# A change to a kernel

A Trainium2 kernel in raw Bass. Each change is traced through the code before it is run; then its result is given, and at the end why.

## The inputs

From the reference program:

~~~python
D_MODEL = 2048
BATCH = 1
SEQ = 256
DEPTH = 2
N_A_LAYERS = DEPTH // 2
N_B_LAYERS = DEPTH - N_A_LAYERS
MLA_HEADS = 16
Q_LORA = 512
KV_LORA = 512
QK_NOPE = 128
QK_ROPE = 64
QK_HEAD = QK_NOPE + QK_ROPE
V_HEAD = 128
MLA_WIDTH = MLA_HEADS * V_HEAD
A_IN_COLS = Q_LORA + KV_LORA + QK_ROPE + MLA_WIDTH
ROPE_THETA = 10000.0
Q_BLOCK = 128
DIL_GROUPS = ((128, 1), (512, 4), (2048, 16))
N_GROUPS = 3
DIL_HEADS = 16
DIL_HEAD_DIM = 128
DIL_WIDTH = DIL_HEADS * DIL_HEAD_DIM
B_Q_COLS = N_GROUPS * DIL_WIDTH
B_IN_COLS = B_Q_COLS + DIL_WIDTH
KV_SHARED_COLS = 2 * N_GROUPS * DIL_WIDTH
LOOKBACK = 128
BAND_BLK = 128
ALIBI_MAX = 8.0
EPS = 1e-6
NEG_INF = -1e30
kernel_name = "yoco_mla_dilated_alibi_hybrid"
_drawn_inputs = setup_inputs
def setup_inputs(seed: int = 0) -> dict:
    key = jax.random.key(seed)
    ks = jax.random.split(key, 20)
    f32 = jnp.float32
    def w(k, shape, fan_in):
        return jax.random.normal(k, shape, f32) * (fan_in ** -0.5)
    def gain(k, shape):
        return 1.0 + 0.02 * jax.random.normal(k, shape, f32)
    nA, nB = N_A_LAYERS, N_B_LAYERS
    return {
        "x": jax.random.normal(ks[0], (BATCH, SEQ, D_MODEL), f32),
        "a_ln": gain(ks[1], (nA, D_MODEL)),
        "a_w_in": w(ks[2], (nA, D_MODEL, A_IN_COLS), D_MODEL),
        "a_ln_q": gain(ks[3], (nA, Q_LORA)),
        "a_w_q_up": w(ks[4], (nA, Q_LORA, MLA_HEADS * QK_HEAD), Q_LORA),
        "a_ln_kv": gain(ks[5], (nA, KV_LORA)),
        "a_w_kv_up": w(ks[6], (nA, KV_LORA, MLA_HEADS * (QK_NOPE + V_HEAD)), KV_LORA),
        "a_q_norm": gain(ks[7], (nA, QK_HEAD)),
        "a_k_norm": gain(ks[8], (nA, QK_HEAD)),
        "a_w_o": w(ks[9], (nA, MLA_WIDTH, D_MODEL), MLA_WIDTH),
        "kv_ln": gain(ks[10], (D_MODEL,)),
        "kv_w": w(ks[11], (D_MODEL, KV_SHARED_COLS), D_MODEL),
        "kv_k_norm": gain(ks[12], (N_GROUPS, DIL_HEAD_DIM)),
        "b_ln": gain(ks[13], (nB, D_MODEL)),
        "b_w_in": w(ks[14], (nB, D_MODEL, B_IN_COLS), D_MODEL),
        "b_q_norm": gain(ks[15], (nB, N_GROUPS, DIL_HEAD_DIM)),
        "b_w_o": w(ks[16], (nB, DIL_WIDTH, D_MODEL), DIL_WIDTH),
    }
def setup_inputs(seed=0):
    import zlib
    import numpy as np
    out = dict(_drawn_inputs(seed))
    spreads = {}
    factors = {'a_ln': 8.0,
     'a_ln_q': 8.0,
     'a_ln_kv': 8.0,
     'a_q_norm': 8.0,
     'a_k_norm': 8.0,
     'kv_ln': 8.0,
     'kv_k_norm': 8.0,
     'b_ln': 8.0,
     'b_q_norm': 8.0}
    for name, (base, spread) in spreads.items():
        noise = np.random.default_rng([zlib.crc32(name.encode()), seed]).standard_normal(out[name].shape)
        drawn = base * np.exp(spread * noise) if base else spread * noise
        out[name] = __import__('jax').numpy.asarray(drawn.astype(out[name].dtype))
    for name, factor in factors.items():
        out[name] = (out[name] * factor).astype(out[name].dtype)
    return out
~~~

## The kernel

This version passes the check below. Parts that the changes do not touch are left out, as marked.

~~~python
from contextlib import ExitStack
import numpy as np
import concourse.bass as bass
from concourse import mybir
F32 = mybir.dt.float32
F32R = mybir.dt.float32r
ALU = mybir.AluOpType
ACT = mybir.ActivationFunctionType
AX_X = mybir.AxisListType.X
P = 128
SEQ = 256
D = 2048
KC = D // P
TILES = SEQ // P
HEADS = 16
PAIRS = HEADS // 2
LORA = 512
LC = LORA // P
ROPE = 64
# ... lines 20 to 25 left out
STEP = 2 * 512
MLA_STEPS = 8
Q_STEP = 2 * 384
B_STEPS = 40
OUT_STEPS = 32
IN_STEPS = 2 * 8 + 1
MLA_0 = IN_STEPS
OUT_A_0 = MLA_0 + MLA_STEPS * PAIRS
B_0 = OUT_A_0 + OUT_STEPS
# ... lines 35 to 41 left out
OUT_FILLS = 4
# ... lines 43 to 70 left out
N_GAINS = _at
# ... lines 72 to 81 left out
def build_program(nc, xT, identity, consts, alibis, gains, w_in, w_pe, w_kv, w_gate, w_q, w_out_a, w_b, w_out_b, outT):
    ctx = ExitStack()
    with ctx:
        def sb(name, shape, dt=F32):
            return ctx.enter_context(nc.sbuf_tensor(name, shape, dt))
        def sem(name):
            return ctx.enter_context(nc.semaphore(name))
# ... lines 89 to 92 left out
        res = sb("res", [P, KC, SEQ])
        xa = split_pair("xa", [P, KC, SEQ])
        xb = split_pair("xb", [P, KC, SEQ])
        lat = tuple(x[:, 0:2 * LC].rearrange("p (w c) k -> p w c k", w=2) for x in xb)
        oT = split_pair("oT", [P, KC, SEQ])
        ident = sb("ident", [P, P])
        phase = sb("phase", [P, N_PHASE])
        gain = sb("gain", [P, N_GAINS])
        k_per = sb("k_per", [P, TILES, ROPE])
        pe_sq = sb("pe_sq", [P, TILES, ROPE])
        pe_ss = sb("pe_ss", [P, TILES])
# ... lines 104 to 107 left out
        rows = sb("rows", [P, 2, TILES, 512])
        prob = sb("prob", [P, 2, 512])
        probT = sb("probT", [P, 512])
        og = sb("og", [P, 2, P])
        ones = sb("ones", [P, 1])
# ... lines 113 to 125 left out
        acc = ctx.enter_context(nc.psum_tensor("acc", [P, 2, TILES, 512], F32))
        score = ctx.enter_context(nc.psum_tensor("score", [P, 512], F32))
        turn = ctx.enter_context(nc.psum_tensor("turn", [P, 512], F32))
        pv_bank = ctx.enter_context(nc.psum_tensor("pv_bank", [P, 512], F32))
        og_bank = ctx.enter_context(nc.psum_tensor("og_bank", [P, 512], F32))
        pv = pv_bank[:, 0:P]
        ogT = og_bank[:, 0:P]
        x_sum = [bank[:, P:P + 1] for bank in (pv_bank, og_bank)]
# ... lines 134 to 144 left out
        rot, rot_a, rot_b = (cst(n).rearrange("p (t u d) -> p t u d", t=TILES, u=2)
                             for n in ("rot", "rot_a", "rot_b"))
# ... lines 147 to 152 stand in the diff
        lo_ready = [sem("lo_dve"), sem("lo_pool")]
        lat_hi = sem("lat_hi")
        x_hi = sem("x_hi")
        o_hi = sem("o_hi")
        slot_used = sem("slot_used")
        set_up = sem("set_up")
# ... lines 159 to 164 stand in the diff
        r_half_ready = sem("r_half_ready")
        h_ready = sem("h_ready")
# ... lines 167 to 170 left out
        rms_ready = sem("rms_ready")
        rows_ready = sem("rows_ready")
# ... lines 173 to 178 stand in the diff
        pe_squares = sem("pe_squares")
        v_act = sem("v_act")
# ... lines 181 to 193 left out
        o_ready = sem("o_ready")
        mask_begun = sem("mask_begun")
# ... lines 196 to 201 stand in the diff
            return n // 2 + 1 if isinstance(n, int) else n[0] * (n[1] // 2) + (static_n // 2 + 1)
# ... lines 203 to 210 stand in the diff
                    if isinstance(n, int):
                        sp.wait_ge(lo_ready[n % 2], (n - RING) // 2 + 1)
                    else:
# ... lines 214 to 223 stand in the diff
            load(16, 16, w_pe, KC * ROPE)
            with sp.Fori(0, PAIRS) as i:
                for k in range(2):
                    load((i, MLA_STEPS), MLA_0 + k, w_kv[i, k], STEP)
                for k in range(4):
                    load((i, MLA_STEPS), MLA_0 + 2 + k, w_gate[i, k], STEP)
# ... lines 230 to 240 left out
            for j in range(OUT_FILLS):
                sp.wait_ge(h_ready, OUT_FILLS + j + 1)
                sp.dma_start(outT[:, 4 * j:4 * j + 4], res[:, 4 * j:4 * j + 4]).then_inc(stored, 16)
            sp.wait_ge(stored, 16 * OUT_FILLS)
        @block.gpsimd
        def _(pool):
            nc.gpsimd.memset(mhalf[:], -0.5).then_inc(set_up, 1)
            nc.gpsimd.memset(ones[:], 1.0).then_inc(set_up, 1)
            nc.gpsimd.memset(half[:], 0.5).then_inc(set_up, 1)
            pool.wait_ge(set_up, 3)
            def lows(n, static_n, width=STEP):
                if static_n % 2 == 0:
                    return
                s = static_n % RING
                pool.wait_ge(hi_ready, step_count(n, static_n) + 1)
                nc.gpsimd.tensor_tensor(w[1][:, s, 0:width], raw[:, s, 0:width], w[0][:, s, 0:width].bitcast(F32),
                                        ALU.subtract).then_inc(lo_ready[1], 1)
            def stream_rms(g):
                pool.wait_ge(x_mean, g + 1)
                nc.gpsimd.tensor_tensor(r[:], x_ms[:], mhalf[:, 0:TILES], ALU.pow).then_inc(r_ready, 1)
            def chain(c, width, times_r):
                pool.wait_ge(means, c + 1)
                if not times_r:
                    nc.gpsimd.tensor_tensor(rms[:, 0:width], ms[:, 0:width], mhalf[:, 0:width], ALU.pow)\
                        .then_inc(rms_ready, 1)
                    return
                nc.gpsimd.tensor_tensor(root[:, 0:width], ms[:, 0:width], mhalf[:, 0:width], ALU.pow)\
                    .then_inc(pool_step, 1)
                pool.wait_ge(pool_step, c + 1 if times_r == "in" else c - (B_CHAIN_0 - 3))
                u = width // TILES
                nc.gpsimd.tensor_tensor(rms[:, 0:width].rearrange("p (t u) -> p t u", t=TILES),
# ... lines 272 to 286 stand in the diff
                        chain(i * 2 + MLA_CHAIN_0, 2 * TILES, None)
                    if s == 7:
                        chain(i * 2 + (MLA_CHAIN_0 + 1), 2 * TILES, None)
# ... lines 290 to 306 stand in the diff
                nc.gpsimd.tensor_tensor(phase[:], phase[:], half[:].broadcast_to([P, N_PHASE]), ALU.mult)\
                    .then_inc(alibi_ready, 1)
# ... lines 309 to 314 left out
        def _(act):
            def highs(n, static_n, width=STEP, count=2):
                for k in range(count):
                    m = n + k if isinstance(n, int) else n
                    sn = static_n + k
                    s = sn % RING
                    if sn >= RING:
                        act.wait_ge(slot_used, step_count(m, sn) - (RING - 1))
                    if isinstance(m, int):
                        act.wait_ge(raw_full[s], 16 * (m // RING + 1))
                    else:
# ... lines 326 to 333 stand in the diff
                nc.scalar.activation(r_half[:], r[:], ACT.Copy, scale=0.5).then_inc(r_half_ready, 1)
            def chain_squares(c, buf, steps, pair, width, by_tile):
                act.wait_ge(slot_used, steps)
                if by_tile:
                    for t in range(TILES):
                        last = nc.scalar.activation(rows[:, buf, t, 0:width], acc[:, pair, t, 0:width], ACT.Square,
                                                    scale=r[:, t:t + 1])
                else:
                    last = nc.scalar.activation(rows[:, buf, :, 0:width], acc[:, pair, :, 0:width], ACT.Square)
                last.then_inc(squares, 1)
            def turned(rnd, dst, width, g=None):
                act.wait_ge(turn_full, rnd + 1)
                if g is None:
                    last = nc.scalar.activation(dst, turn[:, 0:width], ACT.Copy)
# ... lines 348 to 361 stand in the diff
                                     bias=top_neg[:, u:u + 1], accum_out=den[:, u:u + 1])\
                    .then_inc(prob_ready, 1)
            def unit_turned(rnd, u, width):
                turned(rnd, probT[:, 0:width], width)
            def unit_store(U, i, u):
                act.wait_ge(og_turned, U + 1)
                act.sem_inc(store_begun, 1)
# ... lines 369 to 399 stand in the diff
                    last = nc.scalar.activation(gate[:, par, t], acc[:, pair, t, 0:2 * P], ACT.Tanh,
                                                scale=r_half[:, t:t + 1])
                last.then_inc(gate_tanh, 1)
            def mla_keys(i, par):
                pair = (par + MLA_FILL_0) % 2
                chain_squares(i * 2 + MLA_CHAIN_0, MLA_CHAIN_0 % 2, i * MLA_STEPS + (MLA_0 + 2), pair, 2 * P, False)
                nc.scalar.activation(v[:, par * 512:par * 512 + 512].rearrange("p (t d) -> p t d", t=TILES),
                                     acc[:, pair, :, 2 * P:4 * P], ACT.Copy).then_inc(v_act, 1)
            def mla_turned(dst, par, rnd, g, rope_bank):
                base = par * 768
                act.wait_ge(turn_full, rnd + 1)
                nc.scalar.activation(dst[:, base:base + 512], turn[:], ACT.Copy, scale=g)
                nc.scalar.activation(dst[:, base + 512:base + 768], rope_bank[:, P:P + SEQ], ACT.Copy)\
                    .then_inc(turn_read, 1)
# ... lines 414 to 441 left out
            for k in range(OUT_STEPS):
                if k == 2:
                    mla_turned(qT, 1, mla_round(PAIRS, 0), gn("q_nope"), pv_bank)
                mla_attend(PAIRS, k, 2)
# ... lines 446 to 454 stand in the diff
                return i * B_STEPS + (B_0 + 2 * (s0 + steps)), (B_FILL_0 + f) % 2
# ... lines 456 to 464 stand in the diff
                        unit_store(U + (s - 3), i - 1, s - 3)
                    if attend and 1 <= s < 5:
                        unit_turned(b_round(i, s - 1), s - 1, 512)
                    if attend and s < 4:
# ... lines 469 to 490 left out
                    if s == 15:
                        n, pair = b_fill(i, V12)
                        act.wait_ge(slot_used, n)
                        nc.scalar.activation(v[:, 256:768], acc[:, pair, 0], ACT.Copy, scale=r[:, 0:1])\
                            .then_inc(v_act, 1)
                    if s == 17:
                        n, pair = b_fill(i, Q2)
                        chain_squares(i * 4 + (B_CHAIN_0 + 3), 1, n, pair, 256, True)
                    if s == 19:
# ... lines 500 to 506 stand in the diff
                b_pair(i, True)
            U = (PAIRS - 1) * UNITS + B_UNIT_0
# ... lines 509 to 519 left out
        def _(dve):
            def lows(n, static_n, width=STEP):
                if static_n % 2:
                    return
                s = static_n % RING
                dve.wait_ge(hi_ready, step_count(n, static_n) + 1)
                nc.vector.tensor_tensor(w[1][:, s, 0:width], raw[:, s, 0:width], w[0][:, s, 0:width].bitcast(F32),
                                        ALU.subtract).then_inc(lo_ready[0], 1)
            def scaled_stream(dst, ln, j, k):
                nc.vector.tensor_tensor(
                    dst[0][:, 4 * j:4 * j + 4], res[:, 4 * j:4 * j + 4],
                    gn(ln)[:, 4 * j:4 * j + 4].rearrange("p (c k) -> p c k", k=1).broadcast_to([P, 4, SEQ]), ALU.mult)\
                    .then_inc(x_hi, 1)
                dve.wait_ge(x_hi, k + 1)
                for c in range(4 * j, 4 * j + 4):
                    last = nc.vector.scalar_tensor_tensor(out=dst[1][:, c], in0=res[:, c], scalar=gn(ln)[:, c:c + 1],
# ... lines 536 to 559 stand in the diff
            def chain_sums(c, buf, units, span):
                dve.wait_ge(squares, c + 1)
                n = TILES * units
                nc.vector.tensor_reduce(ss[:, 0, 0:n].rearrange("p (t u) -> p t u", t=TILES),
                                        rows[:, buf, :, 0:units * span].rearrange("p t (u d) -> p t u d", u=units),
                                        AX_X, ALU.add).then_inc(sums, 1)
                dve.wait_ge(sums, c + 1)
                nc.vector.tensor_scalar(ms[:, 0:n], ss[:, 0, 0:n], 1.0 / span, EPS, ALU.mult, ALU.add)\
                    .then_inc(means, 1)
# ... lines 569 to 577 left out
            def unit_mask(U, u, bias, width, iteration=None):
# ... lines 579 to 582 left out
                nc.vector.tensor_tensor_reduce(out=prob[:, u % 2, 0:width], in0=score[:, 0:width], in1=bias,
                                               scale=1.0, scalar=-3e38, op0=ALU.add, op1=ALU.max,
                                               accum_out=top[:, u:u + 1]).then_inc(mask_done, 1)
# ... lines 586 to 591 left out
            def unit_out(U, u, g, gates_so_far):
# ... lines 593 to 598 left out
                nc.vector.scalar_tensor_tensor(out=og[:, u % 2], in0=pv, scalar=den_inv[:, u:u + 1], in1=g,
                                               op0=ALU.mult, op1=ALU.mult).then_inc(og_ready, 1)
            def gates(k, dst, pair):
                dve.wait_ge(gate_tanh, k + 1)
                nc.vector.scalar_tensor_tensor(out=dst, in0=dst, scalar=1.0, in1=acc[:, pair, :, 0:256],
                                               op0=ALU.add, op1=ALU.mult).then_inc(gate_step, 1)
                dve.wait_ge(gate_step, k + 1)
# ... lines 606 to 619 stand in the diff
            dve.wait_ge(tables, 3)
            for m2, name in enumerate(("q_rope", "k_rope")):
# ... lines 622 to 628 left out
            def rotate(which, src, dst, units, step):
# ... lines 630 to 633 left out
                nc.vector.tensor_tensor(a[:, :, :, 0:HALF], lo, table(0), ALU.mult)
                nc.vector.tensor_tensor(b[:, :, :, 0:HALF], hi, table(3), ALU.mult)
                nc.vector.tensor_tensor(a[:, :, :, HALF:ROPE], hi, table(2), ALU.mult)
                nc.vector.tensor_tensor(b[:, :, :, HALF:ROPE], lo, table(1), ALU.mult).then_inc(rot_step, 1)
                dve.wait_ge(rot_step, step + 1)
# ... lines 639 to 666 stand in the diff
                nc.vector.tensor_reduce(ss[:, 0, 0:4].rearrange("p (t u) -> p t u", t=TILES),
                                        rows[:, MLA_CHAIN_0 % 2, :, 0:256].rearrange("p t (u d) -> p t u d", u=2),
                                        AX_X, ALU.add).then_inc(sums, 1)
                dve.wait_ge(sums, c + 1)
                nc.vector.tensor_tensor(ss[:, 1, 0:4].rearrange("p (t u) -> p t u", t=TILES),
                                        ss[:, 0, 0:4].rearrange("p (t u) -> p t u", t=TILES),
                                        pe_ss[:].rearrange("p (t u) -> p t u", u=1).broadcast_to([P, TILES, 2]),
                                        ALU.add).then_inc(pe_sums, 1)
# ... lines 675 to 677 left out
            def mla_query_sums(i):
# ... lines 679 to 682 left out
                nc.vector.tensor_reduce(ss[:, 0, 4:8].rearrange("p (t u) -> p t u", t=TILES),
                                        rows[:, (MLA_CHAIN_0 + 1) % 2, :, 256:384].rearrange("p t (u d) -> p t u d", u=2),
                                        AX_X, ALU.add).then_inc(sums, 1)
                dve.wait_ge(sums, c + 1)
                nc.vector.tensor_tensor(ss[:, 1, 0:4], ss[:, 0, 0:4], ss[:, 0, 4:8], ALU.add).then_inc(pe_sums, 1)
# ... lines 688 to 690 left out
            def mla_key_rows(i, par):
# ... lines 692 to 694 left out
                nc.vector.tensor_tensor(rows[:, buf, :, 256:384].rearrange("p t (u d) -> p t u d", u=2),
                                        k_per[:].rearrange("p t (u d) -> p t u d", u=1)
                                        .broadcast_to([P, TILES, 2, ROPE]),
                                        rms_of(2, ROPE), ALU.mult).then_inc(rows_ready, 1)
            def mla_query_rows(i, par):
                c, pair, buf = i * 2 + (MLA_CHAIN_0 + 1), (par + MLA_FILL_0 + 2) % 2, (MLA_CHAIN_0 + 1) % 2
                chain_rows(c, buf, pair, 2, P)
                nc.vector.tensor_tensor(rot, acc[:, pair, :, 256:384].rearrange("p t (u d) -> p t u d", u=2),
                                        rms_of(2, ROPE), ALU.mult).then_inc(rot_step, 1)
# ... lines 704 to 739 left out
            def add_stream(j, step_0, fill_0, h_0):
                dve.wait_ge(slot_used, step_0 + OUT_FILL_END[j] + 1)
                nc.vector.tensor_tensor(res[:, 4 * j:4 * j + 4].rearrange("p (a b) k -> p a b k", a=2),
                                        acc[:, (fill_0 + j) % 2].rearrange("p a (b k) -> p a b k", b=2),
                                        res[:, 4 * j:4 * j + 4].rearrange("p (a b) k -> p a b k", a=2), ALU.add)\
                    .then_inc(h_ready, 1)
                dve.wait_ge(h_ready, h_0 + j + 1)
            for k in range(OUT_STEPS):
                if k == 0:
                    mla_query_rows(PAIRS - 1, 1)
                mla_attend(PAIRS, 0, k, 2)
                if k in OUT_FILL_END:
# ... lines 752 to 757 stand in the diff
                lows(OUT_A_0 + 4 + k, OUT_A_0 + 4 + k)
            def b_unit(i, s, U):
# ... lines 760 to 767 left out
                    unit_mask(U + s, s, alibi[:, s // 2, s % 2], 512, iteration=i - 1)
            def b_pair(i, attend):
# ... lines 770 to 776 stand in the diff
                    for k, (f, at, units) in enumerate(((Q01, 3, 4), (K01, 7, 4), (K2V0, 11, 2), (Q2, 17, 2))):
                        c, pair = i * 4 + (B_CHAIN_0 + k), (B_FILL_0 + f) % 2
                        if s == at:
                            chain_sums(c, (B_CHAIN_0 + k) % 2, units, P)
                        if s == at + 1:
                            if f == K2V0:
                                dve.wait_ge(v_act, i * 2 + (PAIRS + 1))
                            chain_rows(c, (B_CHAIN_0 + k) % 2, pair, units, P).then_inc(rows_ready, 1)
                    if s == 15:
                        dve.wait_ge(slot_used, i * B_STEPS + (B_0 + 32))
                        nc.vector.tensor_scalar(v[:, 768 + 256:2 * 768], acc[:, (B_FILL_0 + V12) % 2, 1], r[:, 1:2],
                                                None, ALU.mult).then_inc(v_dve, 1)
# ... lines 789 to 802 left out
        def _(pe):
            def use_step(n, static_n):
                pe.wait_ge(lo_ready[static_n % 2], half_count(n, static_n))
                return static_n % RING
            def three(out, x, y, start, stop, **more):
                for k, (a, b) in enumerate(((0, 0), (0, 1), (1, 0))):
                    last = nc.tensor.matmul(out, x(a), y(b), start=start and k == 0, stop=stop and k == 2, **more)
                return last
            def project(n, static_n, count, pair, x, chunk_0, chunks, width, start, stop):
                for m in range(count):
                    slot = use_step(n + m if isinstance(n, int) else n, static_n + m)
                    for k in range(chunks):
                        first, final = m == 0 and k == 0, m == count - 1 and k == chunks - 1
                        for t in range(TILES):
                            last = three(acc[:, pair, t, 0:width],
                                         lambda a: x[a][:, chunk_0 + m * chunks + k, t * P:(t + 1) * P],
# ... lines 819 to 830 stand in the diff
                    pe.wait_ge(turn_read, rnd)
                for src, col in blocks:
                    last = nc.tensor.transpose(turn[:, col:col + P], src, ident[:])
                last.then_inc(turn_full, 1)
# ... lines 835 to 837 left out
            def unit_pv(U, u, rnd, values):
                pe.wait_ge(turn_read, rnd + 1)
# ... lines 840 to 845 left out
            def unit_turn_out(U, u):
                pe.wait_ge(og_ready, U + 1)
                if u:
# ... lines 849 to 872 stand in the diff
                pe.wait_ge(turn_read, rnd)
                for h in range(2):
                    for t in range(TILES):
                        nc.tensor.transpose(turn[:, h * SEQ + t * P:h * SEQ + (t + 1) * P],
                                            rows[:, buf, t, h * P:(h + 1) * P], ident[:])
# ... lines 878 to 880 left out
                last.then_inc(turn_full, 1)
# ... lines 882 to 894 left out
            def mla_attend(i, par, s, later):
                for pair, back, stage, u in mla_units(i, s, later):
# ... lines 897 to 904 left out
                    if stage == 0:
                        if u == 0:
                            pe.wait_ge(turn_read, mla_round(i, 1))
# ... lines 908 to 910 left out
            def mla_pair(i, par, later):
                n = (i, MLA_STEPS)
                fill = par + MLA_FILL_0
                for s in range(MLA_STEPS):
                    if s == 0:
                        if later:
                            pe.wait_ge(gate_done, i)
                        else:
                            pe.wait_ge(rows_ready, 2)
# ... lines 920 to 928 stand in the diff
                    if s < 2:
                        project(n, MLA_0 + s, 1, fill % 2, latents[1], 2 * s, 2, 512, s == 0, s == 1)
                    elif s < 6:
                        project(n, MLA_0 + s, 1, (fill + 1) % 2, xa, 4 * (s - 2), 4, 256, s == 2, s == 5)
# ... lines 933 to 945 left out
            def out_projection(step_0, fill_0, last_gate, last_rows, h_0, units, attend):
                for at, (j, q) in enumerate(OUT_ORDER):
                    n = fill_0 + j
                    if q == 0:
                        if j >= 2:
                            pe.wait_ge(h_ready, h_0 + j - 1)
                        elif n % 2 == last_gate[0]:
                            pe.wait_ge(gate_done, last_gate[1])
                        else:
                            pe.wait_ge(rows_ready, last_rows)
# ... lines 956 to 988 left out
            def b_unit(i, s, U):
# ... lines 990 to 995 left out
                if s < 4:
                    if s == 0:
                        pe.wait_ge(turn_read, b_round(i, 0))
                    b_score(U + s, s)
            def b_turn(i, k, rnd, blocks):
                pe.wait_ge(rows_ready, i * 4 + (B_CHAIN_0 + k + 1))
# ... lines 1002 to 1004 left out
            def accumulator_read(i, f, later_pair):
                rows = i * 4 + B_CHAIN_0
                if f == Q01 and later_pair:
                    pe.wait_ge(rows_ready, rows)
                elif f == K01 and later_pair:
                    pe.wait_ge(gate_done, i + PAIRS)
                elif f in (Q01, K01):
                    pe.wait_ge(h_ready, 3 + f)
                elif f == K2V0:
                    pe.wait_ge(rows_ready, rows + 1)
                elif f == V12:
                    pe.wait_ge(rows_ready, rows + 2)
                elif f == Q2:
                    pe.wait_ge(rows_ready, rows + 3)
# ... lines 1019 to 1022 left out
            def b_pair(i, attend):
                for f, (s0, steps, width) in enumerate(B_FILLS):
                    for s in range(s0, s0 + steps):
                        if s == s0:
                            accumulator_read(i, f, attend)
                        if not attend and f == Q01:
                            pe.wait_ge(xb_ready, s - s0 + 1)
                        if not attend and f == K01:
# ... lines 1031 to 1038 stand in the diff
                            b_turn(i, 0, s - 1, 2 * (s - 5))
                        if s in (9, 10):
# ... lines 1041 to 1056 left out
def constants():
    tok = token_order().astype(np.float64)
    at = tok.reshape(TILES, P)
    ident = np.eye(P)
# ... lines 1061 to 1074 left out
def kernel(**inputs):
# ... lines 1076 to 1079 left out
    xT = a["x"][0][order].T.reshape(KC, P, SEQ).transpose(1, 0, 2)
    w_a = a["a_w_in"][0]
    lat, pe_cols, gate_cols = w_a[:, 0:2 * LORA], w_a[:, 2 * LORA:2 * LORA + ROPE], w_a[:, 2 * LORA + ROPE:]
# ... lines 1083 to 1109 left out
    gains = np.concatenate([
# ... lines 1111 to 1127 left out
~~~

## The check

Each version is built for the chip and then run in the instruction-level simulator with its race detector on. The run must end, and the outputs must be finite and agree with the reference within bounds. A version can fail by a data race, a semaphore race, a deadlock, NaN or inf, wrong values, a read of memory that it has not written, or a refusal by the build. The simulator fills memory that was never written with NaN and refuses most reads of bytes that still belong to an earlier tile.

## Change 1, to the kernel above

~~~diff
--- before.py
+++ after.py
@@ -147,6 +147,11 @@
         k_pe = cst("k_pe").rearrange("p (t d) -> p t d", t=TILES)
         def squares_of(j):
             return rows[:, j % 2].rearrange("p t (a k) -> p (t a) k", a=2)
+        def reduced(j):
+            return prob[:, j // 2, (j % 2) * SEQ:(j % 2 + 1) * SEQ]
+        pe_T = og[0:ROPE].rearrange("p a k -> p (a k)")
+        x_loaded = [sem(f"x_loaded{j}") for j in range(4)]
+        gains_loaded = sem("gains_loaded")
         loaded = sem("loaded")
         raw_full = [sem(f"raw_full{s}") for s in range(RING)]
         hi_ready = sem("hi_ready")
@@ -159,6 +164,7 @@
         x_ready = sem("x_ready")
         xb_ready = sem("xb_ready")
         x_squares = sem("x_squares")
+        x_reduced = sem("x_reduced")
         x_sums = sem("x_sums")
         x_mean = sem("x_mean")
         r_ready = sem("r_ready")
@@ -173,6 +179,8 @@
         turn_full = sem("turn_full")
         turn_read = sem("turn_read")
         rot_step = sem("rot_step")
+        pe_T_ready = sem("pe_T_ready")
+        pe_turned = sem("pe_turned")
         pe_ready = sem("pe_ready")
         pe_sums = sem("pe_sums")
         pe_rotated = sem("pe_rotated")
@@ -196,6 +204,8 @@
         store_begun = sem("store_begun")
         alibi_ready = sem("alibi_ready")
         stored = sem("stored")
+        def latent_bank(c, k):
+            return og_bank if (c, k) == (1, 1) else turn
         def step_count(n, static_n):
             return n if isinstance(n, int) else n[0] * n[1] + static_n
         def half_count(n, static_n):
@@ -203,8 +213,9 @@
         block = ctx.enter_context(nc.Block())
         @block.sync
         def _(sp):
-            sp.dma_start(res[:, 0:KC // 2], xT[:, 0:KC // 2]).then_inc(loaded, 16)
-            sp.dma_start(gain[:], gains).then_inc(loaded, 16)
+            sp.dma_start(gain[:], gains).then_inc(gains_loaded, 16)
+            def load_x(j):
+                sp.dma_start(res[:, 4 * j:4 * j + 4], xT[:, 4 * j:4 * j + 4]).then_inc(x_loaded[j], 16)
             def load(n, static_n, src, width):
                 s = static_n % RING
                 if static_n >= RING:
@@ -214,10 +225,11 @@
                         i, per = n
                         sp.wait_ge(lo_ready[static_n % 2], i * (per // 2) + ((static_n - RING) // 2 + 1))
                 sp.dma_start(raw[:, s, 0:width], src).then_inc(raw_full[s], 16)
+            load_x(0)
             for n in range(2 * 8):
                 load(n, n, w_in[n], STEP)
-                if n == 1:
-                    sp.dma_start(res[:, KC // 2:KC], xT[:, KC // 2:KC]).then_inc(loaded, 16)
+                if n in (0, 2, 3):
+                    load_x((0, 2, 3).index(n) + 1)
                 if n == 3:
                     sp.dma_start(ident[:], identity).then_inc(loaded, 16)
                     sp.dma_start(phase[:, 0:N_MLA_CONSTS], consts).then_inc(loaded, 16)
@@ -272,15 +284,15 @@
                                         root[:, 0:width].rearrange("p (t u) -> p t u", t=TILES),
                                         r[:].rearrange("p (t u) -> p t u", u=1).broadcast_to([P, TILES, u]),
                                         ALU.mult).then_inc(rms_ready, 1)
-            for n in range(8):
-                lows(n, n)
-            lows(9, 9)
-            stream_rms(0)
-            lows(11, 11)
-            chain(0, TILES, "in")
-            for n in (13, 15, 17, 19):
-                lows(n, n)
-            chain(1, TILES, "in")
+            lows(1, 1)
+            lows(3, 3)
+            for n in range(IN_STEPS):
+                if n == 7:
+                    stream_rms(0)
+                    chain(0, TILES, "in")
+                if n == 15:
+                    chain(1, TILES, "in")
+                lows(n + 4, n + 4)
             with pool.Fori(0, PAIRS) as i:
                 for s in range(MLA_STEPS):
                     if s == 1:
@@ -290,17 +302,17 @@
                     lows((i, MLA_STEPS), MLA_0 + 4 + s, Q_STEP if s in (2, 3) else STEP)
             for k in range(OUT_STEPS):
                 lows(OUT_A_0 + 4 + k, OUT_A_0 + 4 + k)
-            pool.wait_ge(loaded, 96)
+            pool.wait_ge(loaded, 48)
             pool.sem_inc(alibi_ready, 1)
             def b_pair(i, attend):
                 for s in range(B_QUARTERS):
-                    if not attend and s == 3:
+                    if not attend and s == 2:
                         stream_rms(1)
+                    lows((i, B_STEPS), B_0 + 4 + 2 * s)
                     for k, (at, units) in enumerate(((3, 4), (7, 4), (11, 2), (17, 2))):
                         if s == at:
                             chain(i * 4 + (B_CHAIN_0 + k), units * TILES, "b")
-                    lows((i, B_STEPS), B_0 + 4 + 2 * s)
-                    if attend and s == 4:
+                    if attend and s == 13:
                         halve(i - 1)
             def halve(i):
                 pool.wait_ge(mask_done, i * UNITS + (B_UNIT_0 + UNITS))
@@ -326,8 +338,10 @@
                         act.wait_ge(raw_full[s], m[0] * (16 * m[1] // RING) + 16 * (sn // RING + 1))
                     nc.scalar.activation(w[0][:, s, 0:width], raw[:, s, 0:width], ACT.Copy).then_inc(hi_ready, 1)
             def stream_squares(j, g):
+                if g == 0:
+                    act.wait_ge(x_loaded[j], 16)
                 if j >= 2:
-                    act.wait_ge(x_sums, 4 * g + j - 1)
+                    act.wait_ge(x_reduced, 4 * g + j - 1)
                 nc.scalar.activation(squares_of(j), res[:, 4 * j:4 * j + 4], ACT.Square).then_inc(x_squares, 1)
             def half_r(g):
                 act.wait_ge(r_ready, g + 1)
@@ -348,14 +362,13 @@
                 else:
                     last = nc.scalar.activation(dst, turn[:, 0:width], ACT.Copy, scale=g)
                 last.then_inc(turn_read, 1)
-            def latent_highs(c):
+            def latent_highs(c, k):
                 ln = gn("ln_q" if c == 0 else "ln_kv")
-                for k in range(2):
-                    act.wait_ge(turn_full, 2 * c + k + 1)
-                    for m in range(2):
-                        last = nc.scalar.activation(lat[0][:, c, 2 * k + m], turn[:, m * SEQ:(m + 1) * SEQ], ACT.Copy,
-                                                    scale=ln[:, 2 * k + m:2 * k + m + 1])
-                    last.then_inc(lat_hi, 1)
+                act.wait_ge(turn_full, 2 * c + k + 1)
+                for m in range(2):
+                    last = nc.scalar.activation(lat[0][:, c, 2 * k + m], latent_bank(c, k)[:, m * SEQ:(m + 1) * SEQ],
+                                                ACT.Copy, scale=ln[:, 2 * k + m:2 * k + m + 1])
+                last.then_inc(lat_hi, 1)
             def unit_exp(U, u, width):
                 act.wait_ge(top_ready, U + 1)
                 nc.scalar.activation(prob[:, u % 2, 0:width], prob[:, u % 2, 0:width], ACT.Exp,
@@ -369,31 +382,34 @@
                 nc.scalar.activation(oT[0][:, bass.ds(i * 2 + u // 2, 1), (u % 2) * P:(u % 2 + 1) * P].rearrange(
                     "p a k -> p (a k)"), ogT, ACT.Copy).then_inc(o_hi, 1)
             highs(0, 0, count=4)
-            act.wait_ge(loaded, 80)
+            act.wait_ge(gains_loaded, 16)
             for j in range(2):
                 stream_squares(j, 0)
-            for q in range(2):
-                stream_squares(2 + q, 0)
-                highs(2 * q + 4, 2 * q + 4)
-            highs(8, 8)
-            half_r(0)
-            chain_squares(0, 0, 8, 0, LORA, True)
-            for q in range(3, 6):
-                highs(2 * q + 4, 2 * q + 4)
-            highs(16, 16, KC * ROPE)
-            chain_squares(1, 1, 16, 1, LORA, True)
-            highs(18, 18)
-            latent_highs(0)
-            act.wait_ge(slot_used, IN_STEPS)
+            for n in range(IN_STEPS):
+                if n in (3, 4):
+                    stream_squares(n - 1, 0)
+                if n == 7:
+                    half_r(0)
+                    chain_squares(0, 0, 8, 0, LORA, True)
+                if n in (11, 13):
+                    latent_highs(0, (n - 11) // 2)
+                if n == 15:
+                    chain_squares(1, 1, 16, 1, LORA, True)
+                if n == 16:
+                    act.wait_ge(slot_used, IN_STEPS)
+                    nc.scalar.activation(pe_T, acc[0:ROPE, 0, 0, 0:SEQ], ACT.Copy).then_inc(pe_T_ready, 1)
+                highs(n + 4, n + 4, KC * ROPE if n + 4 == 16 else STEP, count=1)
+            latent_highs(1, 0)
+            latent_highs(1, 1)
+            act.wait_ge(pe_turned, 1)
             for t in range(TILES):
-                last = nc.scalar.activation(k_pe[:, t], acc[:, 0, t, 0:ROPE], ACT.Copy, scale=r[:, t:t + 1])
+                last = nc.scalar.activation(k_pe[:, t], score[:, t * ROPE:(t + 1) * ROPE], ACT.Copy,
+                                            scale=r[:, t:t + 1])
             last.then_inc(pe_ready, 1)
             for t in range(TILES):
-                last = nc.scalar.activation(pe_sq[:, t], acc[:, 0, t, 0:ROPE], ACT.Square, scale=r[:, t:t + 1],
-                                            accum_out=pe_ss[:, t:t + 1])
+                last = nc.scalar.activation(pe_sq[:, t], score[:, t * ROPE:(t + 1) * ROPE], ACT.Square,
+                                            scale=r[:, t:t + 1], accum_out=pe_ss[:, t:t + 1])
             last.then_inc(pe_squares, 1)
-            highs(20, 20, count=1)
-            latent_highs(1)
             def gate_tanhs(steps, par, pair):
                 act.wait_ge(slot_used, steps)
                 for t in range(TILES):
@@ -446,9 +462,10 @@
                 if k == 10:
                     act.wait_ge(mask_done, UNITS * PAIRS)
                     act.dma_start(phase[:], alibis).then_inc(loaded, 16)
-                if k in (16, 17):
-                    act.wait_ge(h_ready, k - 15)
-                    stream_squares(k - 16, 1)
+                if k in (16, 17, 24):
+                    j = (16, 17, 24).index(k)
+                    act.wait_ge(h_ready, j + 1)
+                    stream_squares(j, 1)
                 highs(OUT_A_0 + 4 + k, OUT_A_0 + 4 + k, count=1)
             def b_fill(i, f):
                 s0, steps, _ = B_FILLS[f]
@@ -456,9 +473,10 @@
             def b_pair(i, attend):
                 U = (i - 1) * UNITS + B_UNIT_0 if attend else None
                 for s in range(B_QUARTERS):
-                    if not attend and s < 2:
-                        act.wait_ge(h_ready, s + 3)
-                        stream_squares(2 + s, 1)
+                    highs((i, B_STEPS), B_0 + 4 + 2 * s, count=1)
+                    if not attend and s == 0:
+                        act.wait_ge(h_ready, OUT_FILLS)
+                        stream_squares(3, 1)
                     if not attend and s == 3:
                         half_r(1)
                     if attend and 3 <= s < 7:
@@ -500,7 +518,7 @@
                         turned(b_round(i, 9), qT[:, 1024:1536], 512, q_gain[:, 2:3])
                         n, pair = b_fill(i, GATE)
                         gate_tanhs(n, 0, pair)
-                    highs((i, B_STEPS), B_0 + 4 + 2 * s)
+                    highs((i, B_STEPS), B_0 + 5 + 2 * s, count=1)
             q_gain = gn("q_group")
             b_pair(0, False)
             with act.Fori(1, PAIRS) as i:
@@ -536,24 +554,27 @@
                                                           in1=dst[0][:, c].bitcast(F32), op0=ALU.mult,
                                                           op1=ALU.subtract)
                 return last
-            def latent_lows(c):
+            def latent_lows(c, k):
                 ln = gn("ln_q" if c == 0 else "ln_kv")
-                for k in range(2):
-                    dve.wait_ge(lat_hi, 2 * c + k + 1)
-                    for m in range(2):
-                        last = nc.vector.scalar_tensor_tensor(
-                            out=lat[1][:, c, 2 * k + m], in0=turn[:, m * SEQ:(m + 1) * SEQ],
-                            scalar=ln[:, 2 * k + m:2 * k + m + 1], in1=lat[0][:, c, 2 * k + m].bitcast(F32),
-                            op0=ALU.mult, op1=ALU.subtract)
-                    last.then_inc(turn_read, 1)
+                dve.wait_ge(lat_hi, 2 * c + k + 1)
+                for m in range(2):
+                    last = nc.vector.scalar_tensor_tensor(
+                        out=lat[1][:, c, 2 * k + m], in0=latent_bank(c, k)[:, m * SEQ:(m + 1) * SEQ],
+                        scalar=ln[:, 2 * k + m:2 * k + m + 1], in1=lat[0][:, c, 2 * k + m].bitcast(F32),
+                        op0=ALU.mult, op1=ALU.subtract)
+                last.then_inc(turn_read, 1)
             def unit_low(U, i, u):
                 dve.wait_ge(o_hi, U + 1)
                 at = (bass.ds(i * 2 + u // 2, 1), slice((u % 2) * P, (u % 2 + 1) * P))
                 nc.vector.tensor_tensor(oT[1][:, at[0], at[1]].rearrange("p a k -> p (a k)"), ogT,
                                         oT[0][:, at[0], at[1]].rearrange("p a k -> p (a k)").bitcast(F32),
                                         ALU.subtract).then_inc(o_ready, 1)
+            def stream_reduce(j, g):
+                dve.wait_ge(x_squares, 4 * g + j + 1)
+                nc.vector.tensor_reduce(reduced(j), squares_of(j).rearrange("p c k -> p k c"), AX_X, ALU.add)\
+                    .then_inc(x_reduced, 1)
             def stream_mean(g):
-                dve.wait_ge(x_sums, 4 * g + 4)
+                dve.wait_ge(x_sums, g + 1)
                 for t in range(TILES):
                     last = nc.vector.tensor_scalar(x_ms[:, t:t + 1], x_sum[t], 1.0 / D, EPS, ALU.mult, ALU.add)
                 last.then_inc(x_mean, 1)
@@ -606,14 +627,18 @@
                 for t in range(TILES):
                     last = nc.vector.tensor_scalar(dst[:, t], dst[:, t], r_half[:, t:t + 1], None, ALU.mult)
                 last.then_inc(gate_done, 1)
-            dve.wait_ge(loaded, 80)
-            scaled_stream(xa, "a_ln", 0, 0).then_inc(x_ready, 1)
-            lows(0, 0)
-            lows(2, 2)
-            for j in range(1, 4):
+            dve.wait_ge(gains_loaded, 16)
+            for j in range(4):
+                dve.wait_ge(x_loaded[j], 16)
                 scaled_stream(xa, "a_ln", j, j).then_inc(x_ready, 1)
-                if j < 3:
-                    lows(2 * j + 2, 2 * j + 2)
+                lows(2 * j, 2 * j)
+            for j in range(4):
+                if j == 2:
+                    lows(8, 8)
+                stream_reduce(j, 0)
+            lows(10, 10)
+            stream_mean(0)
+            dve.wait_ge(loaded, 32)
             nc.vector.tensor_scalar(gn("q_nope"), gn("q_nope"), QK ** -0.5, None, ALU.mult).then_inc(tables, 1)
             nc.vector.tensor_scalar(gn("q_rope"), gn("q_rope"), QK ** -0.5, None, ALU.mult).then_inc(tables, 1)
             nc.vector.tensor_scalar(gn("q_group"), gn("q_group"), P ** -0.5, None, ALU.mult).then_inc(tables, 1)
@@ -639,28 +664,28 @@
                 nc.vector.tensor_tensor(dst[:, :, :, 0:HALF], a[:, :, :, 0:HALF], b[:, :, :, 0:HALF], ALU.subtract)
                 return nc.vector.tensor_tensor(dst[:, :, :, HALF:ROPE], a[:, :, :, HALF:ROPE], b[:, :, :, HALF:ROPE],
                                                ALU.add)
-            lows(8, 8)
-            stream_mean(0)
             def latent_rows(c):
-                chain_sums(c, c, 1, LORA)
                 dve.wait_ge(rms_ready, c + 1)
                 nc.vector.tensor_tensor(rows[:, c], acc[:, c], rms[:, 0:TILES].rearrange("p (t d) -> p t d", d=1)
                                         .broadcast_to([P, TILES, LORA]), ALU.mult).then_inc(rows_ready, 1)
+            chain_sums(0, 0, 1, LORA)
             latent_rows(0)
-            for n in (10, 12, 14):
-                lows(n, n)
-            lows(16, 16, KC * ROPE)
-            latent_rows(1)
-            lows(18, 18)
-            latent_lows(0)
+            for n in range(8, IN_STEPS):
+                if n in (11, 13):
+                    latent_lows(0, (n - 11) // 2)
+                if n == 15:
+                    chain_sums(1, 1, 1, LORA)
+                if n == 16:
+                    latent_rows(1)
+                lows(n + 4, n + 4, KC * ROPE if n + 4 == 16 else STEP)
+            latent_lows(1, 0)
+            latent_lows(1, 1)
             dve.wait_ge(pe_ready, 1)
             dve.wait_ge(tables, 5)
             pe4 = k_pe.rearrange("p t (u d) -> p t u d", u=1)
             rotate(1, pe4, k_per[:].rearrange("p t (u d) -> p t u d", u=1), 1, 0).then_inc(pe_rotated, 1)
             dve.wait_ge(pe_rotated, 1)
             dve.wait_ge(pe_squares, 1)
-            lows(20, 20)
-            latent_lows(1)
             def mla_key_sums(i):
                 c = i * 2 + MLA_CHAIN_0
                 dve.wait_ge(squares, c + 1)
@@ -752,6 +777,8 @@
                     j = OUT_FILL_END.index(k)
                     add_stream(j, OUT_A_0, OUT_A_FILL_0, 0)
                     scaled_stream(xb, "b_ln", j, (4, 5, 8, 10)[j]).then_inc(xb_ready, 1)
+                if k in (20, 21, 27):
+                    stream_reduce((20, 21, 27).index(k), 1)
                 if k in (18, 19, 25):
                     j = (18, 19, 25).index(k)
                     scaled_stream(xa, "kv_ln", j, (6, 7, 9)[j]).then_inc(x_ready, 1)
@@ -770,7 +797,8 @@
                 for s in range(B_QUARTERS):
                     if not attend and s == 0:
                         scaled_stream(xa, "kv_ln", OUT_FILLS - 1, 11).then_inc(x_ready, 1)
-                    if not attend and s == 3:
+                        stream_reduce(OUT_FILLS - 1, 1)
+                    if not attend and s == 2:
                         stream_mean(1)
                     if attend:
                         b_unit(i, s, (i - 1) * UNITS + B_UNIT_0)
@@ -819,12 +847,12 @@
                                          lambda b: w[b][:, slot, k * width:(k + 1) * width],
                                          start and first, stop and final)
                     last.then_inc(slot_used, 1)
-            def stream_sums(j, g):
-                pe.wait_ge(x_squares, 4 * g + j + 1)
-                for t in range(TILES):
-                    for c in range(4):
-                        last = nc.tensor.matmul(x_sum[t], squares_of(j)[:, c, t * P:(t + 1) * P], ones[:],
-                                                start=j == 0 and c == 0, stop=j == 3 and c == 3)
+            def stream_sums(g):
+                for j in range(4):
+                    pe.wait_ge(x_reduced, 4 * g + j + 1)
+                    for t in range(TILES):
+                        last = nc.tensor.matmul(x_sum[t], reduced(j)[:, t * P:(t + 1) * P], ones[:],
+                                                start=j == 0, stop=j == 3)
                 last.then_inc(x_sums, 1)
             def turn_rows(rnd, blocks):
                 if not isinstance(rnd, int) or rnd:
@@ -849,24 +877,42 @@
                     pe.wait_ge(o_ready, U)
                 nc.tensor.transpose(ogT, og[:, u % 2], ident[:]).then_inc(og_turned, 1)
             pe.wait_ge(set_up, 3)
-            pe.wait_ge(loaded, 80)
-            for c in range(2):
-                for q in range(4):
-                    if c == 0:
-                        pe.wait_ge(x_ready, q + 1)
-                    n = 8 * c + 2 * q
-                    project(n, n, 2, c, xa, 4 * q, 2, LORA, q == 0, q == 3)
-                    if c == 0:
-                        stream_sums(q, 0)
-            def latent_turns(c):
-                pe.wait_ge(rows_ready, c + 1)
-                for k in range(2):
-                    turn_rows(2 * c + k, [(rows[:, c, t, (2 * k + m) * P:(2 * k + m + 1) * P],
-                                           m * SEQ + t * P) for m in range(2) for t in range(TILES)])
-            latent_turns(0)
+            def latent_turn(c, k):
+                if k == 0:
+                    pe.wait_ge(rows_ready, c + 1)
+                if latent_bank(c, k) is turn and 2 * c + k:
+                    pe.wait_ge(turn_read, 2 * c + k)
+                for m in range(2):
+                    for t in range(TILES):
+                        last = nc.tensor.transpose(
+                            latent_bank(c, k)[:, m * SEQ + t * P:m * SEQ + (t + 1) * P],
+                            rows[:, c, t, (2 * k + m) * P:(2 * k + m + 1) * P], ident[:])
+                last.then_inc(turn_full, 1)
+            for n in range(IN_STEPS - 1):
+                c, m = n // 8, n % 8
+                if c == 0 and m % 2 == 0:
+                    pe.wait_ge(x_ready, m // 2 + 1)
+                project(n, n, 1, c, xa, 2 * m, 2, LORA, m == 0, m == 7)
+                if n == 6:
+                    stream_sums(0)
+                if n == 10:
+                    pe.wait_ge(loaded, 32)
+                if n in (11, 13):
+                    latent_turn(0, (n - 11) // 2)
+            n = IN_STEPS - 1
+            slot = use_step(n, n)
             pe.wait_ge(rows_ready, 1)
-            project(16, 16, 1, 0, xa, 0, KC, ROPE, True, True)
-            latent_turns(1)
+            for c in range(KC):
+                last = three(acc[0:ROPE, 0, 0, 0:SEQ], lambda a: w[a][:, slot, c * ROPE:(c + 1) * ROPE],
+                             lambda b: xa[b][:, c], c == 0, c == KC - 1)
+            last.then_inc(slot_used, 1)
+            latent_turn(1, 0)
+            latent_turn(1, 1)
+            pe.wait_ge(pe_T_ready, 1)
+            for t in range(TILES):
+                last = nc.tensor.transpose(score[:, t * ROPE:(t + 1) * ROPE], pe_T[:, t * P:(t + 1) * P],
+                                           ident[0:ROPE, 0:ROPE])
+            last.then_inc(pe_turned, 1)
             pe.wait_ge(turn_read, 4)
             def mla_turn(c, buf, rnd, rope_bank):
                 pe.wait_ge(rows_ready, c + 1)
@@ -920,9 +966,6 @@
                     if s == 2:
                         if later:
                             pe.wait_ge(rows_ready, i * 2 + MLA_CHAIN_0)
-                        else:
-                            pe.wait_ge(pe_rotated, 1)
-                            pe.wait_ge(pe_squares, 1)
                     if s == 6:
                         pe.wait_ge(rows_ready, i * 2 + (MLA_CHAIN_0 + 1))
                         pe.wait_ge(v_act, i + 1)
@@ -1031,8 +1074,8 @@
                             pe.wait_ge(x_ready, 4 + s - s0 + 1)
                         project((i, B_STEPS), B_0 + 2 * s, 2, (B_FILL_0 + f) % 2, B_X[f], (s - s0) * (KC // steps),
                                 KC // steps // 2, width, s == s0, s == s0 + steps - 1)
-                        if not attend and s < 4:
-                            stream_sums(s, 1)
+                        if not attend and s == 1:
+                            stream_sums(1)
                         if attend:
                             b_unit(i, s, (i - 1) * UNITS + B_UNIT_0)
                         if s in (5, 6):
~~~

### Trace

1. The hunks, in order.
- Views `reduced(j)` (in `prob`) and `pe_T` (`og[0:64]`, 256 wide); semaphores `x_loaded[0..3]`, `gains_loaded`, `x_reduced`, `pe_T_ready`, `pe_turned`; `latent_bank`, giving `og_bank` for (1,1).
- SP: gains and four pieces of `xT` on their own semaphores. `loaded` keeps `ident`, `phase`, and later the alibis.
- Pool: lows re-ordered; `stream_rms(1)` at s=2; lows ahead of chains; `halve` at s=13.
- ACT: input loop one step at a time; split `latent_highs`; rope path through `pe_T` and `score`; squares 2 of group 1 at k=24 and 3 at b s=0; highs split in `b_pair`.
- DVE: `stream_reduce`, split `latent_lows`, `stream_mean` waiting `g+1`, input loop rebuilt.
- PE: `stream_sums(g)` over reduced rows, `latent_turn`, transposed rope projection, waits on `pe_rotated`/`pe_squares` dropped.

2. Loads. `loaded` gets 16+16 in the input phase, and DVE and PE wait 32, the full sum. Alibis bring it to 48, which Pool awaits. Each x piece has one semaphore and one DMA, so 16 means landed, as the Trainium skill's page on DMA requires. ACT no longer waits `loaded` before writing `k_pe` inside `phase`. Could the constants DMA race it? ACT waits `pe_turned`, and PE passed `loaded` 32 at n=10. Closed. `gn(...)` reads on ACT and DVE follow `gains_loaded` 16.

3. Coverage of steps. ACT: 0..3, then n+4 for n=0..16, giving 4..20. Pool: 1, 3, then 5,7,...,19. DVE: 0,2,4,6, then 8, 10, then 12,14,16,18,20. Step 16 has width `KC*ROPE` on both (n=12). Next is MLA_0+4=21. No step is missed or repeated.

4. First trips for deadlock, with the ring of four that the prefetch distance suggests (its constant is left out). ACT `highs(4)` needs `slot_used` 1, meaning PE step 0: `x_ready` 1, low 0. DVE `lows(4)` needs `hi_ready` 5, and `lows(6)` needs 7 (ACT n=2). ACT n=3 `stream_squares(2,0)` needs `x_reduced` 1, which DVE gives after `lows(6)`, already possible. ACT n=4 needs `x_reduced` 2; DVE does reductions 0 and 1 before `lows(8)`, which needs `hi_ready` 9 from ACT n=4. No cycle. Reductions 2 and 3 need `x_squares` 3 and 4, done by then. `lows(10)` needs ACT n=6, `slot_used` 7, incremented by PE step 6 before `stream_sums(0)`.

5. Middle trips. `stream_mean(0)` gets `x_sums` 1; Pool at n=7 has passed lows 9 and gives `r_ready`; ACT n=7 squares need `slot_used` 8, and PE step 7 has low 7 from Pool n=3. Pool's chain 0 is fed by DVE `chain_sums(0)`, then `latent_rows(0)` gives `rows_ready` 1. Pool low 11 waits ACT `highs(11)`, issued after the chain squares; nothing in chain 0 needs low 11.
PE step 11 then `latent_turn(0,0)`: `turn_full` 1; ACT n=11 `lat_hi` 1; DVE n=11 `turn_read` 1. After step 13 `latent_turn(0,1)` waits `turn_read` 1. Step 13's low comes from Pool n=9 and step 12's from DVE n=8. Closed.

6. Last trips. ACT n=15 needs `slot_used` 16; low 15 comes from Pool n=11. Pool n=15 chain 1 precedes low 19, whose high ACT issues after its squares. PE step 16: `half_count(16)` is 9, and DVE has done nine even lows. `latent_turn(1,0)` waits `turn_read` 2, supplied by `latent_lows(0,1)`. (1,1) goes to `og_bank` with no `turn_read` wait: is its old content still read? It held `x_sum[1]`, read in `stream_mean(0)`, which precedes `rows_ready` 2. `turn_read` reaches 4 and PE waits 4 before the rope banks of MLA.

7. Rope path. `acc[0:ROPE,0,0,0:SEQ]` is w-chunk [128,64] transposed times `xa` [128,256]: 64 partitions by 256 columns in one bank. `start` is true only at c=0, k=0, so the zero region (bank × quadrants 0,1) is cleared once, fitting the Trainium skill's PSUM page. `rows_ready` 1 orders it after both readers of `acc[:,0]`. ACT copies into `pe_T` after `slot_used` 17. PE transposes [64,128] with `ident[0:64,0:64]` into [128,64] at `score[:, t*64]`; token order per tile matches `r[:, t:t+1]`, so scaling stays per token.

8. The dropped waits before MLA s=2 guarded `acc[:,0]`. Its only remaining reader is the `pe_T` copy, and PE waited `pe_T_ready` 1. But ACT still reads `score`: may PE write it early? The first score waits `turn_read` for `mla_round(i,1)`, incremented by ACT's `mla_turned`, issued after both reading loops on strict-FIFO ACT. DVE waits `pe_squares` and `pe_rotated` itself. Closed.

9. Buffers. Squares use `rows[:, j%2]`; square 2 waits reduction 0 and square 3 waits reduction 1. ACT's chain squares into `rows[:,0]` follow `r_ready`, hence `x_sums`, hence all four reductions. The rearranged reduction reads [P,256,4], writes [P,256], legal for VectorE in SBUF. The sum over four chunks, then over partitions with `ones` and four j's, gives all 2048 terms.

10. Group 1. ACT k=16,17 square 0,1; DVE k=20,21 reduce; ACT k=24 waits `h_ready` 3 and `x_reduced` 5. `OUT_FILL_END` is left out; highs through local step 27 are already issued, and DVE reaches the add at k if it is at most 24. The `kv_ln` stream for j=2 at k=25 is stream 9, after `xb` stream 8, so the end is at most 25, 23 being the regular place. DVE k=27 takes `x_squares` 7.
Writing `prob` at k=20: last masks are done near k=10 (ACT waits `mask_done` there), and the remaining stages lie before the square phase on the visible schedule; the stage table is left out.

11. `b_pair(0)`. ACT s=0: `highs(B_0+4)` needs `slot_used` B_0+1, then square 3 needs `x_reduced` 6. DVE s=0 reduces 3, reaching 8. PE after steps B_0+2,3 sums and gives `x_sums` 2; DVE s=2 and Pool s=2 follow; ACT s=3 `half_r(1)`. DVE before s=2 needs `highs(B_0+7)`, `slot_used` B_0+4, incremented before the sums. No cycle. `x_sum` reuses banks the earlier version already wrote at s=0.

12. Split highs for later pairs: ACT at s now needs PE quarter s-1 finished. PE at s-1 needs exp of s-2, turned units of earlier quarters and chain rows of earlier quarters; K2V0 at s=8 needs rows from s=4, V12 rows from s=8, Q2 rows from s=12. None needs ACT quarter s. B_0=113 is odd, so Pool takes B_0+4+2s, issued first by ACT. `halve` at s=13 follows the masks of s<4 and precedes the next pair.

13. Weighing: no fault is found. The riskiest new access is ACT reading `score` after PE's waits were dropped, closed by PE's `turn_read` wait on `mla_round(i,1)`; the leftover doubt is the unseen stage tables behind `prob` and k=24. The forecast is a pass.

Verdict before the run: it passes the check (chance of passing: 85 in 100).

### Result

The version passed the check.

## Why change 1 passed

A near version deadlocked:

~~~text
DeadlockException: Deadlock detected!
simulate(): machine quiescent with 65 timeline(s) still parked — deadlock:
  core 0 I-2215: parked on SemWait { wait: SyncWait { sync_type: semaphore, id: 110, ant_name: Some("hi_ready"), wait_mode: sem_ge_imm, wait_value: Some(7), wait_reg: None }, receive_overhead_ns: 7 }
  core 0 I-3412: parked on SemWait { wait: SyncWait { sync_type: semaphore, id: 111, ant_name: Some("lo_dve"), wait_mode: sem_ge_imm, wait_value: Some(4), wait_reg: None }, receive_overhead_ns: 29 }
[cut]
~~~

From that version to this one:

~~~diff
--- before.py
+++ after.py
@@ -387,6 +387,6 @@
                 stream_squares(j, 0)
             for n in range(IN_STEPS):
-                if n in (2, 3):
-                    stream_squares(n, 0)
+                if n in (3, 4):
+                    stream_squares(n - 1, 0)
                 if n == 7:
                     half_r(0)
~~~

The tightest place is ACT's input loop. `stream_squares(2, 0)` waits `x_reduced` 1. DVE gives that only after its first loop, whose last `lows(2 * j, 2 * j)` is `lows(6, 6)`, with a wait for `hi_ready` 7. The seventh increment comes from ACT's `highs` for step 6, issued at n=2.

The near version had `if n in (2, 3): stream_squares(n, 0)` ahead of that `highs`. ACT then waited for reduction 0, while DVE waited for the high that ACT had yet to issue. The message shows `hi_ready` parked at 7, which fits `lows(6, 6)`, and `lo_dve` parked at 4, which likely is PE's `use_step` for step 6 (6 // 2 + 1 = 4). ACT's own wait is in the cut part.

Here `if n in (3, 4): stream_squares(n - 1, 0)` puts square 2 after high 6. Square 3 waits `x_reduced` 2, and DVE does reductions 0 and 1 before `lows(8, 8)`, whose high 8 follows square 3. The rule comes from the code: each engine issues in order, so a wait must be met by work that does not stand behind it. The message confirms it for the near version.

The trace in hindsight. The forecast was right. Step 4 decided it: it places square 2 after high 6 and square 3 before high 8.

Step 12 falls short in "ACT at s now needs PE quarter s-1 finished": that is needed, but it is not the whole wait. With a ring of four, `highs((i, B_STEPS), B_0 + 4 + 2 * s, count=1)` waits for i*40 + B_0 + 2s + 1, the first step of quarter s, as step 11's own B_0+1 at s=0 shows.

Left-out lines or guesses: the ring size in step 4; `mla_round` in step 8; `OUT_FILL_END` and the stage table in step 10, where "23 being the regular place" is a guess; the fill starts in step 12. The pass settles the doubts about k=24 and `prob` for the simulator only; a chip was not run.

To carry over. When a wait is placed inside an engine's prefetch loop, check that the engine meeting it does not first need an item which the waiting engine issues later in that same loop, and recount this at the exact trip where the wait stands.
